# q/k RMS-norm sums moved to split F32R matmuls, with GpSimd sharing the squaring and the attention key/ko slots shifted

A Trainium2 kernel in raw Bass, reviewed for correctness before it was run.

## The reference

~~~python
import math
import jax, jax.numpy as jnp
from jax import lax
import numpy as np
D_MODEL = 2048
BATCH = 1
SEQ = 256
DEPTH = 1
DEC_BATCH = 8
DEC_SEQ = 16
PAST_LEN = 256
CHUNK = 64
N_META = 16
H_ATT = 4
DQK_ATT = 128
DV_ATT = 256
H_M = 4
DQK_M = 128
DV_M = 256
D_FF = 4 * D_MODEL
N_BUCKETS = 32
MAX_DISTANCE = 128
Q_BLOCK = 128
M_BLOCK = 64
EPS = 1e-6
NEG = -1e30
ATT_QK = H_ATT * 2 * DQK_ATT
ATT_V = H_ATT * DV_ATT
M_QK = H_M * DQK_M
M_V = H_M * DV_M
N_IN = 2 * ATT_QK + ATT_V + 2 * M_QK + M_V + 2 * H_M + M_V
kernel_name = 'hymba_diffattn_mlstm_stream_step'
def rms_norm(x, g):
    xf = x.astype(jnp.float32)
    y = xf * lax.rsqrt(jnp.mean(xf * xf, axis=-1, keepdims=True) + EPS)
    return (y * g.astype(jnp.float32)).astype(x.dtype)
def rel_bucket(rel):
    nb = N_BUCKETS // 2
    max_exact = nb // 2
    ret = jnp.where(rel > 0, nb, 0)
    n = jnp.abs(rel)
    nf = jnp.maximum(n, 1).astype(jnp.float32)
    large = max_exact + (jnp.log(nf / max_exact) / math.log(MAX_DISTANCE / max_exact) * (nb - max_exact)).astype(jnp.int32)
    large = jnp.minimum(large, nb - 1)
    return ret + jnp.where(n < max_exact, n, large)
def split_in(z):
    sizes = (ATT_QK, ATT_QK, ATT_V, M_QK, M_QK, M_V, H_M, H_M, M_V)
    idx = [int(c) for c in np.cumsum(sizes)[:-1]]
    return jnp.split(z, idx, axis=-1)
def project(xn, w_in, b_i, b_f, q_norm_g, k_norm_g):
    B, T, _ = xn.shape
    f32 = jnp.float32
    aq, ak, av, mq, mk, mv, mi, mf, mo = split_in(xn @ w_in)
    aq = rms_norm(aq.reshape(B, T, H_ATT, 2, DQK_ATT), q_norm_g)
    ak = rms_norm(ak.reshape(B, T, H_ATT, 2, DQK_ATT), k_norm_g)
    av = av.reshape(B, T, H_ATT, DV_ATT)
    mq = mq.reshape(B, T, H_M, DQK_M).astype(f32)
    mk = mk.reshape(B, T, H_M, DQK_M).astype(f32) * (DQK_M ** -0.5)
    mv = mv.reshape(B, T, H_M, DV_M).astype(f32)
    ig = mi.astype(f32) + b_i.astype(f32)
    lf = jax.nn.log_sigmoid(mf.astype(f32) + b_f.astype(f32))
    og = jax.nn.sigmoid(mo).reshape(B, T, H_M, DV_M)
    return aq, ak, av, mq, mk, mv, ig, lf, og
def diff_lambda(lq1, lk1, lq2, lk2, lam_init):
    f32 = jnp.float32
    return (jnp.exp(jnp.sum(lq1.astype(f32) * lk1.astype(f32)))
            - jnp.exp(jnp.sum(lq2.astype(f32) * lk2.astype(f32))) + lam_init)
def diff_attn_block(q, k, v, qpos, qchunk, kpos, kchunk, rel_bias, lam, lam_init, subln_g):
    s = jnp.einsum('bqhcd,bkhcd->bchqk', q, k, preferred_element_type=jnp.float32) * (DQK_ATT ** -0.5)
    bias = jnp.transpose(rel_bias[rel_bucket(kpos[None, :] - qpos[:, None])], (2, 0, 1))
    s = s + bias.astype(jnp.float32)
    s = jnp.where(kchunk[None, :] <= qchunk[:, None], s, NEG)
    p = jax.nn.softmax(s, axis=-1)
    w = p[:, 0] - lam * p[:, 1]
    o = jnp.einsum('bhqk,bkhd->bqhd', w.astype(v.dtype), v)
    return rms_norm(o, subln_g) * (1.0 - lam_init)
def diff_attn_prompt(q, k, v, pos, chunk, rel_bias, lam, lam_init, subln_g):
    B, L = q.shape[:2]
    nqb = -(-L // Q_BLOCK)
    pad = nqb * Q_BLOCK - L
    qp = jnp.pad(q, ((0, 0), (0, pad), (0, 0), (0, 0), (0, 0)))
    qp = jnp.moveaxis(qp.reshape(B, nqb, Q_BLOCK, H_ATT, 2, DQK_ATT), 1, 0)
    posp = jnp.pad(pos, (0, pad), mode='edge').reshape(nqb, Q_BLOCK)
    chp = jnp.pad(chunk, (0, pad), mode='edge').reshape(nqb, Q_BLOCK)
    def one(args):
        qb, qpb, qcb = args
        return diff_attn_block(qb, k, v, qpb, qcb, pos, chunk, rel_bias, lam, lam_init, subln_g)
    out = lax.map(one, (qp, posp, chp))
    return jnp.moveaxis(out, 0, 1).reshape(B, nqb * Q_BLOCK, H_ATT, DV_ATT)[:, :L]
def mlstm_chunkwise(q, k, v, ig, lf, C0, n0, m0, blk):
    B, L = q.shape[:2]
    nb = L // blk
    def to_blocks(a):
        return jnp.moveaxis(a.reshape((B, nb, blk) + a.shape[2:]), 1, 0)
    xs = tuple(to_blocks(a) for a in (q, k, v, ig, lf))
    causal = jnp.tril(jnp.ones((blk, blk), dtype=bool))
    def step(carry, blkin):
        C, n, m = carry
        qb, kb, vb, ib, fb = blkin
        bh = jnp.moveaxis(jnp.cumsum(fb, axis=1), 1, 2)
        ih = jnp.moveaxis(ib, 1, 2)
        D = bh[:, :, :, None] - bh[:, :, None, :] + ih[:, :, None, :]
        D = jnp.where(causal, D, NEG)
        inter = bh + m[:, :, None]
        mt = jnp.maximum(inter, jnp.max(D, axis=-1))
        A = jnp.exp(D - mt[..., None]) * jnp.einsum('bthd,bshd->bhts', qb, kb)
        iw = jnp.exp(inter - mt)
        num = (jnp.einsum('bhts,bshe->bthe', A, vb)
               + jnp.moveaxis(iw, 1, 2)[..., None] * jnp.einsum('bhed,bthd->bthe', C, qb))
        den = jnp.sum(A, axis=-1) + iw * jnp.einsum('bhd,bthd->bht', n, qb)
        den = jnp.maximum(jnp.abs(den), jnp.exp(-mt))
        h = num / jnp.moveaxis(den, 1, 2)[..., None]
        bl = bh[:, :, -1]
        g = bl[:, :, None] - bh + ih
        m_new = jnp.maximum(bl + m, jnp.max(g, axis=-1))
        sw = jnp.exp(g - m_new[..., None])
        dec = jnp.exp(bl + m - m_new)
        C_new = dec[..., None, None] * C + jnp.einsum('bhs,bshe,bshd->bhed', sw, vb, kb)
        n_new = dec[..., None] * n + jnp.einsum('bhs,bshd->bhd', sw, kb)
        return (C_new, n_new, m_new), h
    (C, n, m), hs = lax.scan(step, (C0, n0, m0), xs)
    h = jnp.moveaxis(hs, 0, 1).reshape(B, L, H_M, DV_M)
    return h, C, n, m
def merge_and_ffn(x, att, hm, og, mnorm_g, w_out, norm2_g, w_up, w_down):
    B, T, _ = x.shape
    hm = rms_norm(hm, mnorm_g.reshape(H_M, DV_M)).astype(x.dtype) * og
    mix = jnp.concatenate([att.reshape(B, T, ATT_V), hm.reshape(B, T, M_V)], axis=-1)
    x = x + mix @ w_out
    u = jax.nn.relu(rms_norm(x, norm2_g) @ w_up)
    return x + jnp.square(u) @ w_down
def setup_inputs(seed: int = 0) -> dict:
    key = jax.random.key(seed)
    ks = jax.random.split(key, 32)
    f32 = jnp.float32
    def nrm(k, shape, s):
        return s * jax.random.normal(k, shape, f32)
    return {
        'x_prompt': nrm(ks[0], (BATCH, SEQ, D_MODEL), 1.0),
        'x_sample': nrm(ks[1], (DEC_BATCH, DEC_SEQ, D_MODEL), 1.0),
        'cache_k': nrm(ks[2], (DEPTH, DEC_BATCH, PAST_LEN, H_ATT, 2 * DQK_ATT), 1.0),
        'cache_v': nrm(ks[3], (DEPTH, DEC_BATCH, PAST_LEN, H_ATT, DV_ATT), 1.0),
        'state_C': nrm(ks[4], (DEPTH, DEC_BATCH, H_M, DV_M, DQK_M), 1.0),
        'state_n': nrm(ks[5], (DEPTH, DEC_BATCH, H_M, DQK_M), 1.0),
        'state_m': nrm(ks[6], (DEPTH, DEC_BATCH, H_M), 1.0),
        'meta_tokens': nrm(ks[7], (N_META, D_MODEL), 1.0),
        'rel_bias': nrm(ks[8], (N_BUCKETS, H_ATT), 0.5),
        'norm1_g': 1.0 + nrm(ks[9], (DEPTH, D_MODEL), 0.02),
        'w_in': nrm(ks[10], (DEPTH, D_MODEL, N_IN), D_MODEL ** -0.5),
        'b_i': nrm(ks[11], (DEPTH, H_M), 0.1),
        'b_f': 3.0 + nrm(ks[12], (DEPTH, H_M), 0.1),
        'q_norm_g': 1.0 + nrm(ks[13], (DEPTH, DQK_ATT), 0.02),
        'k_norm_g': 1.0 + nrm(ks[14], (DEPTH, DQK_ATT), 0.02),
        'lambda_q1': nrm(ks[15], (DEPTH, DQK_ATT), 0.1),
        'lambda_k1': nrm(ks[16], (DEPTH, DQK_ATT), 0.1),
        'lambda_q2': nrm(ks[17], (DEPTH, DQK_ATT), 0.1),
        'lambda_k2': nrm(ks[18], (DEPTH, DQK_ATT), 0.1),
        'subln_g': 1.0 + nrm(ks[19], (DEPTH, DV_ATT), 0.02),
        'mnorm_g': 1.0 + nrm(ks[20], (DEPTH, M_V), 0.02),
        'w_out': nrm(ks[21], (DEPTH, D_MODEL, D_MODEL), D_MODEL ** -0.5),
        'norm2_g': 1.0 + nrm(ks[22], (DEPTH, D_MODEL), 0.02),
        'w_up': nrm(ks[23], (DEPTH, D_MODEL, D_FF), D_MODEL ** -0.5),
        'w_down': nrm(ks[24], (DEPTH, D_FF, D_MODEL), D_FF ** -0.5),
    }
def reference(x_prompt, x_sample, cache_k, cache_v, state_C, state_n, state_m, meta_tokens, rel_bias,
              norm1_g, w_in, b_i, b_f, q_norm_g, k_norm_g, lambda_q1, lambda_k1, lambda_q2, lambda_k2,
              subln_g, mnorm_g, w_out, norm2_g, w_up, w_down):
    f32 = jnp.float32
    B, S, _ = x_prompt.shape
    Bd, Td, _ = x_sample.shape
    Pc = cache_k.shape[2]
    L = S + N_META
    Lp = -(-L // M_BLOCK) * M_BLOCK
    pad = Lp - L
    meta = jnp.broadcast_to(meta_tokens.astype(x_prompt.dtype)[None], (B, N_META, D_MODEL))
    xp = jnp.concatenate([meta, x_prompt], axis=1)
    xs = x_sample
    p_pos = jnp.arange(L, dtype=jnp.int32)
    p_chunk = jnp.where(p_pos < N_META, -1, (p_pos - N_META) // CHUNK)
    s_kpos = jnp.arange(Pc + Td, dtype=jnp.int32)
    s_qpos = s_kpos[Pc:]
    def padt(a, val):
        return jnp.pad(a, ((0, 0), (0, pad)) + ((0, 0),) * (a.ndim - 2), constant_values=val)
    kp, vp, Cp, np_, mp = [], [], [], [], []
    ksl, vsl, Csl, nsl, msl = [], [], [], [], []
    for l in range(DEPTH):
        lam_init = 0.8 - 0.6 * math.exp(-0.3 * l)
        lam = diff_lambda(lambda_q1[l], lambda_k1[l], lambda_q2[l], lambda_k2[l], lam_init)
        aq, ak, av, mq, mk, mv, ig, lf, og = project(rms_norm(xp, norm1_g[l]), w_in[l], b_i[l], b_f[l],
                                                     q_norm_g[l], k_norm_g[l])
        att = diff_attn_prompt(aq, ak, av, p_pos, p_chunk, rel_bias, lam, lam_init, subln_g[l])
        hm, C, n, m = mlstm_chunkwise(padt(mq, 0.0), padt(mk, 0.0), padt(mv, 0.0), padt(ig, NEG), padt(lf, 0.0),
                                      jnp.zeros((B, H_M, DV_M, DQK_M), f32), jnp.zeros((B, H_M, DQK_M), f32),
                                      jnp.zeros((B, H_M), f32), M_BLOCK)
        xp = merge_and_ffn(xp, att, hm[:, :L], og, mnorm_g[l], w_out[l], norm2_g[l], w_up[l], w_down[l])
        kp.append(ak.reshape(B, L, H_ATT, 2 * DQK_ATT))
        vp.append(av)
        Cp.append(C)
        np_.append(n)
        mp.append(m)
        aq, ak, av, mq, mk, mv, ig, lf, og = project(rms_norm(xs, norm1_g[l]), w_in[l], b_i[l], b_f[l],
                                                     q_norm_g[l], k_norm_g[l])
        k_new = ak.reshape(Bd, Td, H_ATT, 2 * DQK_ATT)
        k_all = jnp.concatenate([cache_k[l].astype(k_new.dtype), k_new], axis=1).reshape(Bd, Pc + Td, H_ATT, 2, DQK_ATT)
        v_all = jnp.concatenate([cache_v[l].astype(av.dtype), av], axis=1)
        att = diff_attn_block(aq, k_all, v_all, s_qpos, s_qpos // CHUNK, s_kpos, s_kpos // CHUNK,
                              rel_bias, lam, lam_init, subln_g[l])
        hm, C, n, m = mlstm_chunkwise(mq, mk, mv, ig, lf, state_C[l].astype(f32), state_n[l].astype(f32),
                                      state_m[l].astype(f32), Td)
        xs = merge_and_ffn(xs, att, hm, og, mnorm_g[l], w_out[l], norm2_g[l], w_up[l], w_down[l])
        ksl.append(k_new)
        vsl.append(av)
        Csl.append(C)
        nsl.append(n)
        msl.append(m)
    y_prompt = xp[:, N_META:]
    y_sample = xs
    return (y_prompt, y_sample,
            jnp.stack(kp), jnp.stack(vp), jnp.stack(Cp), jnp.stack(np_), jnp.stack(mp),
            jnp.stack(ksl), jnp.stack(vsl), jnp.stack(Csl), jnp.stack(nsl), jnp.stack(msl))
_drawn_inputs = setup_inputs
def setup_inputs(seed=0):
    import zlib
    import numpy as np
    out = dict(_drawn_inputs(seed))
    spreads = {}
    factors = {'q_norm_g': 4.987, 'k_norm_g': 2.852, 'subln_g': 5.732, 'mnorm_g': 8.0, 'norm2_g': 3.436}
    for name, (base, spread) in spreads.items():
        noise = np.random.default_rng([zlib.crc32(name.encode()), seed]).standard_normal(out[name].shape)
        drawn = base * np.exp(spread * noise) if base else spread * noise
        out[name] = __import__('jax').numpy.asarray(drawn.astype(out[name].dtype))
    for name, factor in factors.items():
        out[name] = (out[name] * factor).astype(out[name].dtype)
    return out
~~~

## The kernel before

This version passed the check below.

Parts that the change does not touch are left out, as marked.

~~~python
import math
from contextlib import ExitStack
import concourse.bass as bass
from concourse import mybir
P = 128
D = 2048
KT = D // P
SEQ, BD, TD, PAST, META = 256, 8, 16, 256, 16
CHUNK = 64
NH, DQ, DV = 4, 128, 256
DFF = 4 * D
NS = BD * TD
NPR = META + SEQ
TOK = NS + NPR
ROWS = (NS, P, P, NPR - 2 * P)
STARTS = (NPR, 0, P, 2 * P)
SAMPLE = slice(NPR, TOK)
LIVE = slice(META, TOK)
TAIL = ROWS[3]
KEYS = PAST + TD
ATTW = NH * 2 * DQ
N_MQ = 2 * ATTW + NH * DV
N_GATE = N_MQ + 2 * NH * DQ + NH * DV
N_MO = N_GATE + 2 * NH
EPS = 1e-6
NEG = -1e30
BUCKETS, MAXDIST = 32, 128
SPAN = 2 * NPR
RELMAX = NPR - 1
LAM_INIT = 0.8 - 0.6 * math.exp(0.0)
ATT_SCALE = DQ ** -0.5
QKEYS = (P + META, NPR)
F32 = mybir.dt.float32
F32R = mybir.dt.float32r
ALU = mybir.AluOpType
ACT = mybir.ActivationFunctionType
T_QK = 0
T_AV = 16
T_M = 24
T_HEADS = 42
T_OUT = 48
T_OUT2 = 56
T_MLP = 64
GROUPS = 4
PER_GROUP = 2 * KT
T_END = T_MLP + GROUPS * PER_GROUP
X_TURNED = (range(8, 12), range(12, 16), (), ())
X_AHEAD, X_LATER = range(0, 6), (range(6, 8), range(8, 12), range(12, 16), ())
X_HALF = (P - META) // 2
# ... lines 50 to 54 left out
        self.of[key] = (bank, n)
        self.count[bank] = n + 1
    def __getitem__(self, key):
        return self.of[key]
STEPS = [x for n in range(BD) for x in (n, ("p", n // 2, n % 2))]
def is_stream(step):
    return isinstance(step, int)
def keys_of(step):
    return KEYS if is_stream(step) else QKEYS[step[2]]
def w_parts(step):
    if is_stream(step):
        return [(0, P), (P, P), (None, P)]
    nk = keys_of(step)
    return [(at, min(P, nk - at)) for at in range(0, nk, P)]
FIRST_PAIR, PER_PAIR, TILE_LATER = 4, 8, 4
KEYS_AT = (-4, -2)
STEP_AT = (("scores", 0), ("exp", 0), ("weights", 0), ("turn", 3), ("out", 4), ("osum", 4), ("oroot", 5), ("oturn", 7))
OUT_STEPS = ("osum", "oroot", "oturn")
HEAD_AT = (("rows", 0), ("decay", 0), ("scores", 1), ("expo", 1), ("ksw", 1), ("states", 2), ("weigh", 3), ("cn", 4),
           ("take0", 4), ("take1", 5), ("take2", 5), ("take3", 6), ("num", 6), ("hsum", 6), ("cp", 7), ("og", 7),
           ("hroot", 8), ("hturn", 11), ("gate", 11))
EXPO_LATE, EXPO_TAIL = 3 * P, 5 * P
DVX = DV + 2
PER_HEAD = 13
FIRST_HEAD = 2
def in_order(steps):
    return sorted(steps, key=lambda s: s[0])
def gate_plan():
    plan = [(n, "gate", n) for n in range(18)]
    plan += [(4, "rb", 0), (9, "rb", 1)]
    plan += [(1, "lamp", 0), (3, "lam", 0)]
    return in_order(plan)
AV_AHEAD = T_M - T_AV - 2
def live_only(t):
    return t < 8 or T_M <= t < T_M + NH or T_M + 16 <= t < T_OUT
def att_plan():
    last = 4 * (T_HEADS - T_M) - 1
    plan = [(1, "mask", 0)]
    plan += [(4 * (j - AV_AHEAD), "av", j) for j in range(AV_AHEAD, 8)] + [(4 * j + 2, "ko", j) for j in range(8)]
    for n, step in enumerate(STEPS):
        s = FIRST_PAIR + PER_PAIR * (n // 2) + TILE_LATER * (n % 2)
        if is_stream(step):
            plan += [(s + KEYS_AT[0], "keys", (step, 0)), (s + KEYS_AT[1], "keys", (step, 1))]
        plan += [(min(s + at, last), what, n) for what, at in STEP_AT]
    return in_order(plan)
def head_plan():
    last = 4 * (T_OUT - T_HEADS - 1)
    plan = [(FIRST_HEAD - 1, "enter", 0), (last + 1, "att_mix", 0), (last + 2, "att_mix", 1)]
    for h in range(NH):
        s = FIRST_HEAD + PER_HEAD * h
        for what, at in HEAD_AT:
            plan.append((s + at, "take", (h, int(what[4:]))) if what.startswith("take") else (s + at, what, h))
        plan.append((max(s + 12, last + 5 + h), "mix", h))
    plan.append((FIRST_HEAD + PER_HEAD * (NH - 1) + 10, "nout", 0))
    return in_order(plan)
GATE_PLAN, ATT_PLAN, HEAD_PLAN = gate_plan(), att_plan(), head_plan()
Y_PLAN = [(r, c) for c in range(4) for r in range(3)]
Y_STARTS = (NPR, META, META + P)
Y_OUT = 2 * len(Y_PLAN)
Y_OUT_SUMMED = 2 * 2 * 4
LAST_IN_BANK = [("nout")] + [(x, *y, NH - 1) for x, y in (("num", (0,)), ("num", (1,)), ("num", (2,)), ("cp", ()),
                                                          ("hT", (0,)), ("hT", (1,)))]
class Side:
# ... lines 118 to 120 left out
    def __call__(self):
        self.slot += 1
        while self.due is not None and self.due <= self.slot:
            self.due = next(self.work, None)
    def finish(self):
# ... lines 126 to 190 left out
def build(nc, x_prompt, x_sample, cache_k, cache_v, state_C, state_n, state_m, meta_tokens, rel_bias, norm1_g,
# ... lines 192 to 194 left out
          k_sample, v_sample, C_sample, n_sample, m_sample):
    ctx = ExitStack()
    uses = plan_banks()
    with ctx:
        def sb(name, shape, dt=F32, scope=None):
            return (scope or ctx).enter_context(nc.sbuf_tensor(name, shape, dt))
        def sem(name):
            return ctx.enter_context(nc.semaphore(name))
        bias_rows = nc.dram_tensor("bias_rows", [NH, P, SPAN], F32).ap()
        mv_mo = nc.dram_tensor("mv_mo", [2 * 2 * NH, P, TOK], F32).ap()
        gate_rows = nc.dram_tensor("gate_rows", [3, NH, TOK], F32).ap()
# ... lines 206 to 209 left out
        a_lo = sb("a_lo", [P, KT, TOK], F32R)
        with ExitStack() as s:
            y_rows = sb("y_rows", [P, 3, D], scope=s)
        zt = sb("zt", [P, 16, TOK])
        z = zt[:].rearrange("p j t -> p (j t)")
        m1 = sb("m1", [P, 8, TOK])
        stage = sb("stage", [P, 4, TOK])
        with ExitStack() as s:
            gz = sb("gz", [P, 4 * NH * DV], scope=s)
        with ExitStack() as s:
            av_rows = sb("av_rows", [P, 4, NH * DV], scope=s)
        C_rows = sb("C_rows", [P, BD, 2, P])
        C_T = sb("C_T", [P, BD, DVX])
        gate8, fpre, ipre, lf, bcum, mrow, arow, crow, emrow, swrow = (
            gz[:, n * TOK:(n + 1) * TOK] for n in range(10))
        iwrow = gate8
        ident = sb("ident", [P, P])
        ones = sb("ones", [P, P])
        rstd_x = sb("rstd_x", [P, TOK])
        o_rows = sb("o_rows", [P, 2, DV])
        ocol = sb("ocol", [P, 2, 6])
        n_sq = sb("n_sq", [P, 2, TOK])
        n_y = sb("n_y", [P, 2, TOK])
        n_t = sb("n_t", [P, TOK])
        g1 = sb("g1", [P, KT])
        g1_rows = sb("g1_rows", [KT, P])
        g2 = sb("g2", [P, KT])
        g_q = sb("g_q", [P, 1])
        g_k = sb("g_k", [P, 1])
        g_sub = sb("g_sub", [P, 2])
        g_m = sb("g_m", [P, NH * 2])
        m0 = sb("m0", [NH, BD])
        m_out = sb("m_out", [NH, BD + 1])
        cols = sb("cols", [P, 2, 4, NH])
        emcol = sb("emcol", [P, 3, NH])
        hc = sb("hc", [P, 9, 3])
# ... lines 246 to 251 left out
        y_st = sb("y_st", [P, 7, 3])
        gate_b = sb("gate_b", [NH, 2])
        relb = sb("relb", [NH * BUCKETS, 1])
        with ExitStack() as s:
            xn = sb("xn", [P, 4, D], scope=s)
            diag = sb("diag", [P, 4, P], scope=s)
            gw_raw = sb("gw_raw", [P, KT * 8 + P], scope=s)
            gw_hi = sb("gw_hi", [P, KT * 8 + P], F32R, scope=s)
            gw_lo = sb("gw_lo", [P, KT * 8 + P], F32R, scope=s)
            rb_b = sb("rb_b", [NH * BUCKETS, P], scope=s)
            oh = sb("oh", [NH * BUCKETS, SPAN], scope=s)
            rb_rows = sb("rb_rows", [P, NH, SPAN], scope=s)
        with ExitStack() as s:
            kc = sb("kc", [P, 2, ATTW], scope=s)
            vc = sb("vc", [P, 2, 2, NH * DV], scope=s)
            kT = sb("kT", [P, 8, PAST], scope=s)
            s_sb = sb("s_sb", [P, 2, KEYS], scope=s)
            w_sb = sb("w_sb", [P, 2, KEYS], scope=s)
            w_new = sb("w_new", [P, 2, P], scope=s)
            wT = sb("wT", [P, 2, 3, P], scope=s)
            bias_s = sb("bias_s", [P, KEYS], scope=s)
            bias_p = sb("bias_p", [P, NH, sum(QKEYS)], scope=s)
            smx = sb("smx", [P, 4, 2], scope=s)
            ko = sb("ko", [P, 4, P], scope=s)
            amask = s_sb
        with ExitStack() as s:
            cB = sb("cB", [P, NH, TOK], scope=s)
            iwB = sb("iwB", [P, NH, NS], scope=s)
            mvo = sb("mvo", [P, 2, 4, TOK], scope=s)
            og_abs = sb("og_abs", [P, 2, TOK], scope=s)
            k_rows = sb("k_rows", [P, 4, P], scope=s)
# ... lines 283 to 298 left out
        acc = [ctx.enter_context(nc.psum_tensor(f"acc{i}", [P, 512], F32)) for i in range(2)]
        ssb = ctx.enter_context(nc.psum_tensor("ssb", [P, 512], F32))
        bank = [ctx.enter_context(nc.psum_tensor(f"bank{i}", [P, 512], F32)) for i in range(5)]
        bank.append(ssb)
        raw_landed = [sem(f"raw_landed{i}") for i in range(4)]
        hi_ready, lo_ready, w_used = sem("hi_ready"), sem("lo_ready"), sem("w_used")
        acc_free = sem("acc_free")
        full = [sem(f"bank_full{i}") for i in range(6)]
        free = [sem(f"bank_free{i}") for i in range(6)]
# ... lines 308 to 312 left out
        def fill(e, key):
# ... lines 314 to 316 left out
            return bank[b]
        def filled(ins, key):
            ins.then_inc(full[uses[key][0]], 1)
        def take(e, key):
# ... lines 321 to 325 left out
        def read_out(e, *keys):
            for key in keys:
                b, n = uses[key]
                e.wait_ge(free[b], n + 1)
        def done(e, *keys):
            for key in keys:
                b, n = uses[key]
# ... lines 333 to 358 left out
        def split_lo(e, pair, j, after=None):
            for q in range(4):
                slot = 2 * j + q // 2
                e.wait_ge(hi_ready, 8 * pair + 4 * j + q + 1)
                e.tensor_tensor(w_lo[:, q], raw[:, slot, 4 * (q % 2):4 * (q % 2) + 4, :],
                                w_hi[:, q].bitcast(F32), ALU.subtract).then_inc(lo_ready, 1)
                if after:
                    after(q)
        def mm_tile(e, pair, j, hi, lo, before=None, after=None, at=slice(0, TOK), used=None):
            for q in range(4):
                out = acc[j][:, at]
                if q == 0 and not (isinstance(pair, int) and pair == 0):
                    e.wait_ge(acc_free, (2 * pair + j if used is None else used) - 1)
                e.wait_ge(lo_ready, 8 * pair + 4 * j + q + 1)
                if before:
# ... lines 374 to 388 left out
        def mm_out(e, t, after=None):
            half, c = out_at(t)
            def free(k, r):
                if half == 0 and c == 0:
                    if r < 2:
                        e.wait_ge(acc_free, T_OUT - 1 + r)
                    else:
                        read_out(e, ("o", STEPS[-1]))
# ... lines 397 to 426 left out
        def x2_due(t, q):
            if t == T_MLP:
                return [(), (12, 13, 14, 15), (), ()][q]
            n = 4 * (t - T_OUT2 - 2) + q - 1
            return (4 * (n // 8) + n % 8,) if 0 <= n < 24 and n % 8 < 4 else ()
        def x2_bank(k):
            if k == KT - 1:
                return bank[1]
            return down_banks[k // 4 % 2][k % 4 % 3]
        def mm_down(e, g, c2, half, tail=False):
            def products(kq, q, r):
                k = 4 * kq + q
# ... lines 439 to 441 left out
                out, rows = down_banks[half][r][:], slice(Y_STARTS[r], Y_STARTS[r] + P)
                e.matmul(out, a_hi[:, k, rows], hi_w, start=k == 0, stop=False, skip_group_check=True)
                e.matmul(out, a_hi[:, k, rows], lo_w, start=False, stop=False, skip_group_check=True)
                last = e.matmul(out, a_lo[:, k, rows], hi_w, start=False, stop=k == KT - 1, skip_group_check=True)
                if k == KT - 1 and r < 2:
                    last.then_inc(S("y_summed"), 1)
                if r == 2:
                    last.then_inc(w_used, 1)
            for kq in range(4):
                pair, j = g * KT + 4 * c2 + (T_MLP // 2 + KT // 2 + 2 * half + kq // 2), kq % 2
                for qs in ((0, 1, 2, 3),) if tail and kq == 3 else ((0,), (1,), (2,), (3,)):
                    e.wait_ge(lo_ready, 8 * pair + 4 * j + qs[-1] + 1)
                    e.wait_ge(S("u_lo_made"), KT * g + (4 * kq + qs[-1] + 3))
# ... lines 455 to 459 left out
        n_mean, n_root = stage[:, 0:2], stage[:, 2:4]
        def pair_cols(u):
            return LIVE if u < 4 else slice(0, TOK)
        @block.gpsimd
        def _(e):
            def dma(out, in_, name):
                return e.dma_start(out, in_).then_inc(S(name), 16)
            e.memset(ident[:], 0.0).then_inc(S("consts"), 1)
            e.memset(ones[:], 1.0).then_inc(S("consts"), 1)
            e.wait_ge(S("consts"), 2)
            e.affine_select(out=ident[:], in_=ident[:], compare_op=ALU.not_equal, fill=1.0, base=0,
                            pattern=[[-1, P]], channel_multiplier=1).then_inc(S("consts"), 1)
            dma(xn[0:META, 1], meta_tokens, "x_small")
            dma(xn[0:TAIL, 3], x_prompt[0, 2 * P - META:SEQ], "x_small")
            e.memset(gw_raw[:, KT * 8:], 0.0).then_inc(S("gw_padded"), 1)
            e.wait_ge(S("x_in3"), 16 * 4)
            with nc.allow_non_contiguous_dma("small parameters, one element per partition"):
                dma(gw_raw[:, 0:KT * 8].rearrange("p (k n) -> p k n", n=8),
                    w_in[0, :, N_GATE:N_MO].rearrange("(k p) n -> p k n", p=P), "gw_in")
                dma(g2[:], norm2_g[0].rearrange("(k p) -> p k", p=P), "params")
                dma(g_q[:], q_norm_g.rearrange("o p -> p o"), "params")
                dma(g_k[:], k_norm_g.rearrange("o p -> p o"), "params")
                dma(g_sub[:], subln_g[0].rearrange("(k p) -> p k", p=P), "params")
                dma(g_m[:], mnorm_g[0].rearrange("(k p) -> p k", p=P), "params")
                for n, l in enumerate((lambda_q1, lambda_k1, lambda_q2, lambda_k2)):
                    dma(lamv[:, n:n + 1], l.rearrange("o p -> p o"), "params")
                for h in range(NH):
                    dma(relb[BUCKETS * h:BUCKETS * (h + 1)], rel_bias[:, h:h + 1], "params")
                dma(gate_b[:, 0:1], b_i.rearrange("o h -> h o"), "params")
                dma(gate_b[:, 1:2], b_f.rearrange("o h -> h o"), "params")
                dma(m0[:], state_m[0].rearrange("b h -> h b"), "params")
# ... lines 491 to 505 left out
                                                        ap=[[SPAN - 1, 32], [1, KEYS]]), "bias_in")
                for i in range(2):
                    dma(bias_p[:, h, i * QKEYS[0]:i * QKEYS[0] + QKEYS[i]],
                        bass.AP(tensor=bias_rows.tensor, offset=at - META - P * i,
                                ap=[[SPAN - 1, P], [1, QKEYS[i]]]), "bias_in")
            dma(amask[:], attn_mask.rearrange("i p k -> p i k"), "bias_in")
            for b in range(2):
                dma(vc[:, b], cache_v[0, b].rearrange("(a p) h n -> p a (h n)", p=P), f"vc_in{b}")
            e.wait_ge(S("rows_exp"), 3)
            dma(gate_rows[0], crow[0:NH], "rows_out")
            dma(gate_rows[2, :, 0:NS], iwrow[0:NH, 0:NS], "rows_out")
            e.wait_ge(S("m_out_made"), 2)
            with nc.allow_non_contiguous_dma("small"):
                dma(m_sample[0].rearrange("b h -> h b"), m_out[:, 0:BD], "m_stored")
                dma(m_prompt[0].rearrange("o h -> h o"), m_out[:, BD:BD + 1], "m_stored")
            read_out(e, *[("av", j) for j in range(8)])
            dma(v_sample[0].rearrange("b t h n -> (b t) (h n)"), av_rows[:, 0], "v_stored")
            vp = v_prompt[0, 0].rearrange("t h n -> t (h n)")
            dma(vp[0:2 * P].rearrange("(r p) n -> p r n", p=P), av_rows[:, 1:3], "v_stored")
            dma(vp[2 * P:NPR], av_rows[0:TAIL, 3], "v_stored")
            for b in range(1, BD):
                done(e, ("kT", b - 1, 3))
                dma(kc[:], cache_k[0, b].rearrange("(a p) h n -> p a (h n)", p=P), "kc_in")
                if b >= 2:
                    done(e, ("o", b - 2))
                    dma(vc[:, b % 2], cache_v[0, b].rearrange("(a p) h n -> p a (h n)", p=P), f"vc_in{b % 2}")
            e.wait_ge(S("w_made"), len(STEPS))
            e.wait_ge(S("ko_out"), 48 * 8)
            done(e, ("o", STEPS[-1]))
            e.wait_ge(S("v_stored"), 48)
            e.wait_ge(S("rows_out"), 32)
# ... lines 537 to 573 left out
            with e.Fori(0, GROUPS) as g:
                with e.Fori(0, KT // 2) as i:
                    for j in range(2):
                        e.wait_ge(S("u_hi_made"), KT * g + 2 * i + j + 1)
                        e.tensor_tensor(a_lo[:, bass.ds(2 * i + j, 1), LIVE], n_sq[:, j:j + 1, LIVE],
                                        a_hi[:, bass.ds(2 * i + j, 1), LIVE].bitcast(F32),
                                        ALU.subtract).then_inc(S("u_lo_made"), 1)
            for n, (r, c) in enumerate(Y_PLAN[:-3]):
                e.wait_ge(S("y_added"), Y_OUT + 12 * (GROUPS - 1) + n + 1)
# ... lines 583 to 591 left out
        def _(e):
# ... lines 593 to 603 left out
            def spill(tile):
                if T_M + 8 <= tile < T_OUT:
                    e.wait_ge(acc_free, tile + 1)
                    e.dma_start(mv_mo[tile - T_M - 8], stage[:, tile % 2]).then_inc(S(f"spilled{tile % 2}"), 16)
            def load_x(c):
# ... lines 609 to 638 left out
        def _(e):
# ... lines 640 to 654 left out
            def square_rows(r):
                e.activation(gz[0:ROWS[r], 0:D], xn[0:ROWS[r], r], ACT.Square,
                             accum_out=st4[0:ROWS[r], 0, r:r + 1]).then_inc(S("x_squared"), 1)
                e.wait_ge(S("x_squared"), r + 1)
# ... lines 659 to 675 left out
                        e.activation(crow[0:NH], lf[0:NH], ACT.Exp, scale=-1.0).then_inc(S("f_exp"), 1)
                        e.wait_ge(S("f_exp"), 1)
                        e.activation(arow[0:NH], crow[0:NH], ACT.Ln, bias=1.0).then_inc(S("f_ln"), 1)
                    elif (what, n) == ("gate", 13):
                        e.wait_ge(S("rows_ready"), 1)
                        e.activation(emrow[0:NH], mrow[0:NH], ACT.Exp, scale=-1.0).then_inc(S("rows_exp"), 1)
                        e.activation(swrow[0:NH], swrow[0:NH], ACT.Exp).then_inc(S("rows_exp"), 1)
                        e.activation(iwrow[0:NH, 0:NS], iwrow[0:NH, 0:NS], ACT.Exp).then_inc(S("rows_exp"), 1)
            side = Side(gate_work())
            for t in range(2, 8):
                split_hi(e, (t + 1) // 2, (t + 1) % 2, after=lambda q: side())
            side.finish()
            with e.Fori(4, T_AV // 2) as p:
                split_hi(e, p, 1)
                split_hi(e, p + 1, 0)
            def qk_norm(t, q):
                u = t - T_AV
                cols = pair_cols(u)
                if q == 0:
                    if u:
                        done(e, ("n", u - 1, 1))
                    e.activation(n_sq[:, :, cols], zt[:, 2 * u:2 * u + 2, cols], ACT.Square).then_inc(S("n_squared"), 1)
                elif q == 2:
                    read_out(e, ("n", u, 0), ("n", u, 1))
                    e.activation(n_root[:, :, cols], n_mean[:, :, cols], ACT.Ln).then_inc(S("n_logged"), 1)
                    e.wait_ge(S("n_logged"), u + 1)
                    if u:
                        e.wait_ge(S("n_done"), u)
                    e.activation(n_y[:, :, cols], n_root[:, :, cols], ACT.Exp, scale=-0.5).then_inc(S("n_rooted"), 1)
                    e.wait_ge(S("n_rooted"), u + 1)
                    e.activation(n_root[:, :, cols], n_y[:, :, cols], ACT.Square).then_inc(S("n_y2"), 1)
            for t in range(T_AV, T_M):
                split_hi(e, (t + 1) // 2, (t + 1) % 2, after=lambda q: qk_norm(t, q))
            def att_work():
                for slot, what, n in ATT_PLAN:
                    yield slot
                    step = STEPS[n] if what in ("exp", "turn", *OUT_STEPS) else None
                    if what == "ko":
                        b = take(e, ("ko", n))
                        if n == 0:
                            e.wait_ge(S("kc_in"), 16)
                        else:
                            e.wait_ge(S("ko_out"), 48 * n)
                        e.activation(ko[:, 0:3].rearrange("p r n -> p (r n)"), b[:, 0:3 * P], ACT.Copy)
                        taken(e.activation(ko[0:TAIL, 3], b[0:TAIL, 3 * P:4 * P], ACT.Copy), ("ko", n))
                        read_out(e, ("ko", n))
                        kp, cs = k_prompt[0, 0].rearrange("t h n -> t (h n)"), slice(n * P, (n + 1) * P)
                        e.dma_start(k_sample[0].rearrange("b t h n -> (b t) (h n)")[:, cs],
                                    ko[:, 0]).then_inc(S("ko_out"), 16)
                        e.dma_start(kp[0:2 * P, cs].rearrange("(r p) n -> p r n", p=P),
                                    ko[:, 1:3]).then_inc(S("ko_out"), 16)
                        e.dma_start(kp[2 * P:NPR, cs], ko[0:TAIL, 3]).then_inc(S("ko_out"), 16)
                    elif what == "keys":
                        i = 2 * n[1]
                        k = take(e, ("kT", n[0], i))
                        if n[0]:
                            done(e, ("s", n[0] - 1, 1))
                        taken(e.activation(kT[:, 2 * i:2 * i + 2].rearrange("p c k -> p (c k)"), k[:], ACT.Copy),
                              ("kT", n[0], i))
# ... lines 735 to 741 left out
                    elif what == "turn":
                        w = take(e, ("w", step))
                        if n >= 2:
                            done(e, ("o", STEPS[n - 2]))
                        parts = w_parts(step)
                        wide = [x for x in parts if x[1] == P]
# ... lines 748 to 787 left out
            def head_work():
                for slot, what, h in HEAD_PLAN:
# ... lines 790 to 851 left out
                    elif what == "att_mix":
                        e.wait_ge(w_used, 4 * (T_OUT - 1) + h + 1)
                        read_out(e, *[("oT", a) for a in STEPS])
                        for k in range(4 * h, 4 * h + 4):
                            e.activation(a_hi[:, k, LIVE], zt[:, k, LIVE], ACT.Copy).then_inc(S("mix_hi_made"), 1)
            side = Side(head_work())
            for t in range(T_HEADS, T_OUT2):
# ... lines 859 to 878 left out
            def first_up(q):
                new_x(T_MLP, q)
                if q == 3:
# ... lines 882 to 884 left out
                    e.activation(y_st[:, 4], y_st[:, 3], ACT.Exp, scale=-0.5).then_inc(S("y_rooted"), 1)
            def split_up(g, first=False):
                e.wait_ge(w_used, 4 * PER_GROUP * g + 4 * T_MLP)
                def pair(i, after):
                    for j in range(2):
                        split_hi(e, g * KT + i + (T_MLP // 2 + j), 1 - j, after=after if j == 0 else None)
                        e.wait_ge(S("u_made"), KT * g + 2 * i + j + 1)
                        at = bass.ds(2 * i + j, 1)
                        e.activation(a_hi[:, at, LIVE], n_sq[:, j:j + 1, LIVE], ACT.Copy).then_inc(S("u_hi_made"), 1)
                if first:
                    pair(0, first_up)
# ... lines 896 to 913 left out
        def _(e):
            tt, ts, stt = e.tensor_tensor, e.tensor_scalar, e.scalar_tensor_tensor
            e.memset(st4[:, 0], 1.0).then_inc(S("st_set"), 1)
            e.memset(zt[:, 0:8, 0:META], 0.0).then_inc(S("z_set"), 1)
            b = take(e, "g1")
            taken(e.tensor_copy(g1[:], b[:, 0:KT]), "g1")
# ... lines 920 to 944 left out
            e.wait_ge(S("gw_hi_made"), 1)
            tt(gw_lo[:], gw_raw[:], gw_hi[:].bitcast(F32), ALU.subtract).then_inc(S("gw_lo_made"), 1)
            b = take(e, "rstd")
            taken(e.tensor_copy(rstd_x[:], b[:, 0:TOK]), "rstd")
            read_out(e, "rstd")
            def scaled(p, j, out, scale=None, at=slice(0, TOK)):
# ... lines 951 to 954 left out
                else:
                    ins = stt(out[:, :, at], a, scale, r, ALU.mult, ALU.mult)
                ins.then_inc(acc_free, 1)
            scaled(0, 0, zt[:, 0:1], at=LIVE)
            split_lo(e, 1, 0)
# ... lines 960 to 1015 left out
            def gate_work():
                for slot, what, n in GATE_PLAN:
# ... lines 1018 to 1024 left out
                    elif what == "lam":
                        read_out(e, "lam")
                        stt(nlam[:], lame[:, 1:2], -LAM_INIT, lame[:, 0:1], ALU.add,
                            ALU.subtract).then_inc(S("lam_ready"), 1)
                    elif what == "rb":
                        for h in range(NH):
# ... lines 1031 to 1045 left out
            def qk_norm(t, q):
# ... lines 1047 to 1055 left out
                elif q == 3:
# ... lines 1057 to 1059 left out
                    e.wait_ge(S("n_nwt"), 2 * u + 1)
                    stt(n_y[:, :, cols], n_root[:, :, cols], 1.5, n_y[:, :, cols], ALU.add, ALU.mult).then_inc(S("n_nwt"), 1)
                    e.wait_ge(S("n_nwt"), 2 * u + 2)
                    pair = zt[:, 2 * u:2 * u + 2, cols]
                    stt(pair, pair, (g_q if u < 4 else g_k)[:, 0:1], n_y[:, :, cols], ALU.mult,
                        ALU.mult).then_inc(S("n_done"), 1)
            def take_av(n):
# ... lines 1067 to 1069 left out
                taken(e.tensor_copy(av_rows[0:TAIL, 3, cs], b[0:TAIL, 3 * P:4 * P]), ("av", n))
            e.wait_ge(acc_free, T_AV)
            e.wait_ge(S("rows_out"), 32)
            read_out(e, "gcols")
# ... lines 1074 to 1281 left out
            def head_work():
                for slot, what, h in HEAD_PLAN:
# ... lines 1284 to 1287 left out
                    elif what == "att_mix":
                        for k in range(4 * h, 4 * h + 4):
                            e.wait_ge(S("mix_hi_made"), k + 1)
                            tt(a_lo[:, k, LIVE], zt[:, k, LIVE], a_hi[:, k, LIVE].bitcast(F32),
                               ALU.subtract).then_inc(S("mix_lo_made"), 1)
                    elif what == "rows":
                        b = take(e, ("kn", h))
# ... lines 1295 to 1312 left out
                    elif what == "og":
                        e.wait_ge(S("og_step"), 3 * h + 3)
                        stt(vo[:, 2:4], vo[:, 2:4], 0.0, og_abs[:], ALU.min, ALU.subtract).then_inc(S("og_log"), 1)
                    elif what == "gate":
                        e.wait_ge(S("og_made"), h + 1)
# ... lines 1318 to 1322 left out
                    elif what == "mix":
                        read_out(e, ("hT", 0, h), ("hT", 1, h))
                        for x in range(2):
                            k = 8 + 2 * h + x
                            e.wait_ge(S("mix_hi_made"), k + 1)
                            tt(a_lo[:, k, LIVE], m1[:, h + 4 * x, LIVE], a_hi[:, k, LIVE].bitcast(F32),
                               ALU.subtract).then_inc(S("mix_lo_made"), 1)
                    elif what == "nout":
                        b = take(e, "nout")
# ... lines 1332 to 1335 left out
            def new_x(t, q):
                for k in x2_due(t, q):
                    e.wait_ge(S("x2_hi_made"), k + 1)
                    stt(x2g_lo[:, k, LIVE], x2_bank(k)[:, LIVE], g2[:, k:k + 1], x2g_hi[:, k, LIVE].bitcast(F32),
                        ALU.mult, ALU.subtract).then_inc(S("x2_lo_made"), 1)
            for t in range(T_OUT2, T_MLP):
                def after(q):
# ... lines 1343 to 1348 left out
            def first_up(q):
# ... lines 1350 to 1355 left out
                elif q == 3:
# ... lines 1357 to 1366 left out
                    e.wait_ge(S("rstd2_ready"), 1)
            def up(g, first=False):
                def pair(i, after):
                    for j in range(2):
                        t = KT * g + 2 * i + j
                        split_lo(e, g * KT + i + (T_MLP // 2 + j), 1 - j, after=after if j == 0 else None)
                        tile_done(e, g * KT + i + T_MLP // 2, j)
                        tt(n_t[:, LIVE], acc[j][:, LIVE], rstd_x[:, LIVE], ALU.mult).then_inc(acc_free, 1)
                        e.wait_ge(acc_free, KT * g + 2 * i + (T_OUT + j + 1))
                        e.wait_ge(S("u_lo_made"), t + 1)
                        stt(n_sq[:, j, LIVE], n_t[:, LIVE], 0.0, n_t[:, LIVE], ALU.max,
# ... lines 1378 to 1411 left out
        def _(e):
            def mm(out, lhsT, rhs, start, stop):
                return e.matmul(out, lhsT, rhs, start=start, stop=stop, skip_group_check=True)
            def turn(key, blocks):
# ... lines 1416 to 1439 left out
            for r in range(4):
                last = mm(b[:, STARTS[r]:STARTS[r] + ROWS[r]], ones[:], diag[:, r, 0:ROWS[r]], True, True)
            filled(last, "rstd")
            e.wait_ge(S("gw_lo_made"), 1)
            b = fill(e, "gates")
            for k in range(KT):
                mm(b[:, 0:TOK], gw_hi[:, 8 * k:8 * k + P], a_hi[:, k], k == 0, False)
                mm(b[:, 0:TOK], gw_hi[:, 8 * k:8 * k + P], a_lo[:, k], False, False)
                last = mm(b[:, 0:TOK], gw_lo[:, 8 * k:8 * k + P], a_hi[:, k], False, k == KT - 1)
            filled(last, "gates")
            def gate_work():
                for slot, what, n in GATE_PLAN:
                    yield slot
                    if what == "lam":
                        e.wait_ge(S("lam_prod"), 1)
                        b = fill(e, "lam")
                        filled(mm(b[:, 0:2], ones[:], lamp[:], True, True), "lam")
                    elif what == "rb":
                        e.wait_ge(S("rb_b_made"), 1)
                        for h in range(NH):
                            rows = slice(BUCKETS * h, BUCKETS * (h + 1))
                            b = fill(e, ("rb", h, n))
                            filled(mm(b[:, 0:NPR], rb_b[rows], oh[rows, NPR * n:NPR * (n + 1)], True, True), ("rb", h, n))
                    elif n == 17:
                        e.wait_ge(S("rows_exp"), 3)
# ... lines 1465 to 1467 left out
                        for a, row in enumerate((arow, swrow)):
                            for r in range(4):
                                last = e.transpose(b[0:ROWS[r], 4 * (4 * a + r):4 * (4 * a + r) + NH],
                                                   row[0:NH, STARTS[r]:STARTS[r] + ROWS[r]], ident[0:NH, 0:NH])
                        filled(last, "gcols")
            side = Side(gate_work())
            for t in range(2, 8):
                mm_tile(e, t // 2, t % 2, a_hi, a_lo, at=LIVE, after=lambda q: side())
            side.finish()
            with e.Fori(4, T_AV // 2) as p:
                for j in range(2):
                    mm_tile(e, p, j, a_hi, a_lo)
            def qk_sums(t, q):
                u = t - T_AV
                if q == 0 and u >= 2:
                    turn_av(u - 2)
                elif q == 1:
                    e.wait_ge(S("n_squared"), u + 1)
                    for x in range(2):
                        b = fill(e, ("n", u, x))
                        filled(mm(b[:, pair_cols(u)], ones[:], n_sq[:, x, pair_cols(u)], True, True), ("n", u, x))
            def turn_av(n):
                e.wait_ge(acc_free, T_AV + n + 1)
                turn_rows(("av", n), m1[:, n])
            def turn_rows(key, tile):
                b = fill(e, key)
                for at, src in row_blocks(tile):
                    last = e.transpose(b[0:src.shape[1], at:at + P], src, ident[:])
                filled(last, key)
            for t in range(T_AV, T_M):
                mm_tile(e, t // 2, t % 2, a_hi, a_lo, after=lambda q: qk_sums(t, q))
            def scores(n, b):
                if is_stream(b):
                    read_out(e, *[("kT", b, i) for i in range(4)])
                for c in range(2):
                    s_ = fill(e, ("s", b, c))
                    if is_stream(b):
                        q0 = NPR + b * TD
                        for h in range(NH):
                            hc = 2 * h + c
                            q = z[:, hc * TOK + q0:hc * TOK + q0 + 32]
                            out = s_[32 * h:32 * h + 32]
                            mm(out[:, 0:PAST], q, kT[:, hc], True, True)
                            last = mm(out[:, PAST:KEYS], q, zt[:, 8 + hc, q0:q0 + TD], True, True)
                    else:
                        _, h, i = b
                        hc, q0 = 2 * h + c, META + i * P
                        last = mm(s_[:, 0:QKEYS[i]], zt[:, hc, q0:q0 + P], zt[:, 8 + hc, 0:QKEYS[i]], True, True)
                    filled(last, ("s", b, c))
            def turn_weights(n, b):
                e.wait_ge(S("w_made"), n + 1)
                w = fill(e, ("w", b))
                for x, (at, width) in enumerate(w_parts(b)):
                    src = w_new[:, b % 2] if at is None else w_sb[:, n % 2, at:at + width]
                    last = e.transpose(w[0:width, x * P:(x + 1) * P], src, ident[:])
                filled(last, ("w", b))
            def out(n, b):
                o = fill(e, ("o", b))
# ... lines 1526 to 1615 left out
            def head_work():
                for slot, what, h in HEAD_PLAN:
                    yield slot
                    if what == "enter":
                        e.wait_ge(acc_free, T_M + 8)
                        e.wait_ge(S("ml_in"), 16 * 5)
                        turn("nT", [(0, n_in[:])])
# ... lines 1623 to 1722 left out
INS = ['x_prompt', 'x_sample', 'cache_k', 'cache_v', 'state_C', 'state_n', 'state_m', 'meta_tokens', 'rel_bias',
       'norm1_g', 'w_in', 'b_i', 'b_f', 'q_norm_g', 'k_norm_g', 'lambda_q1', 'lambda_k1', 'lambda_q2', 'lambda_k2',
       'subln_g', 'mnorm_g', 'w_out', 'norm2_g', 'w_up', 'w_down']
OUTS = [(1, SEQ, D), (BD, TD, D), (1, 1, NPR, NH, 2 * DQ), (1, 1, NPR, NH, DV), (1, 1, NH, DV, DQ),
        (1, 1, NH, DQ), (1, 1, NH), (1, BD, TD, NH, 2 * DQ), (1, BD, TD, NH, DV), (1, BD, NH, DV, DQ),
        (1, BD, NH, DQ), (1, BD, NH)]
def kernel(**inputs):
# ... lines 1730 to 1737 left out
    for name, a in given.items():
        arrays[f"in_{name}"] = a
        args.append(nc.dram_tensor(f"in_{name}", a.shape, mybir.dt.from_np(a.dtype), kind="ExternalInput").ap())
    for i, shape in enumerate(OUTS):
        args.append(nc.dram_tensor(f"out_{i}", shape, F32, kind="ExternalOutput").ap())
# ... lines 1743 to 1746 left out
~~~

## The change

The sum of squares for the q/k norm used a plain fp32 matmul of `ones` by `n_sq`. It becomes two F32R matmuls against an exact `ones_r`: a rounded high part `n_hi` from ScalarE, and the remainder `n_lo` that GpSimd forms from its own fp32 squares. The square for the next pair is issued one step early so that TensorE does not wait for it. The new buffers sit under `kT`, which is not needed until attention, and the second key step and the `ko` steps move one slot later to spread the work.

~~~diff
--- before.py
+++ after.py
@@ -66,9 +66,9 @@
         return [(0, P), (P, P), (None, P)]
     nk = keys_of(step)
     return [(at, min(P, nk - at)) for at in range(0, nk, P)]
 FIRST_PAIR, PER_PAIR, TILE_LATER = 4, 8, 4
-KEYS_AT = (-4, -2)
+KEYS_AT = (-4, -1)
 STEP_AT = (("scores", 0), ("exp", 0), ("weights", 0), ("turn", 3), ("out", 4), ("osum", 4), ("oroot", 5), ("oturn", 7))
 OUT_STEPS = ("osum", "oroot", "oturn")
 HEAD_AT = (("rows", 0), ("decay", 0), ("scores", 1), ("expo", 1), ("ksw", 1), ("states", 2), ("weigh", 3), ("cn", 4),
            ("take0", 4), ("take1", 5), ("take2", 5), ("take3", 6), ("num", 6), ("hsum", 6), ("cp", 7), ("og", 7),
@@ -89,9 +89,9 @@
     return t < 8 or T_M <= t < T_M + NH or T_M + 16 <= t < T_OUT
 def att_plan():
     last = 4 * (T_HEADS - T_M) - 1
     plan = [(1, "mask", 0)]
-    plan += [(4 * (j - AV_AHEAD), "av", j) for j in range(AV_AHEAD, 8)] + [(4 * j + 2, "ko", j) for j in range(8)]
+    plan += [(4 * (j - AV_AHEAD), "av", j) for j in range(AV_AHEAD, 8)] + [(4 * j + 3, "ko", j) for j in range(8)]
     for n, step in enumerate(STEPS):
         s = FIRST_PAIR + PER_PAIR * (n // 2) + TILE_LATER * (n % 2)
         if is_stream(step):
             plan += [(s + KEYS_AT[0], "keys", (step, 0)), (s + KEYS_AT[1], "keys", (step, 1))]
@@ -224,8 +224,9 @@
             gz[:, n * TOK:(n + 1) * TOK] for n in range(10))
         iwrow = gate8
         ident = sb("ident", [P, P])
         ones = sb("ones", [P, P])
+        ones_r = sb("ones_r", [P, P], F32R)
         rstd_x = sb("rstd_x", [P, TOK])
         o_rows = sb("o_rows", [P, 2, DV])
         ocol = sb("ocol", [P, 2, 6])
         n_sq = sb("n_sq", [P, 2, TOK])
@@ -263,8 +264,11 @@
             rb_rows = sb("rb_rows", [P, NH, SPAN], scope=s)
         with ExitStack() as s:
             kc = sb("kc", [P, 2, ATTW], scope=s)
             vc = sb("vc", [P, 2, 2, NH * DV], scope=s)
+            with ExitStack() as s_n:
+                n_hi = sb("n_hi", [P, 2, TOK], F32R, scope=s_n)
+                n_lo = sb("n_lo", [P, 2, TOK], F32R, scope=s_n)
             kT = sb("kT", [P, 8, PAST], scope=s)
             s_sb = sb("s_sb", [P, 2, KEYS], scope=s)
             w_sb = sb("w_sb", [P, 2, KEYS], scope=s)
             w_new = sb("w_new", [P, 2, P], scope=s)
@@ -471,8 +475,9 @@
                             pattern=[[-1, P]], channel_multiplier=1).then_inc(S("consts"), 1)
             dma(xn[0:META, 1], meta_tokens, "x_small")
             dma(xn[0:TAIL, 3], x_prompt[0, 2 * P - META:SEQ], "x_small")
             e.memset(gw_raw[:, KT * 8:], 0.0).then_inc(S("gw_padded"), 1)
+            e.tensor_copy(ones_r[:], ones[:]).then_inc(S("ones_r_made"), 1)
             e.wait_ge(S("x_in3"), 16 * 4)
             with nc.allow_non_contiguous_dma("small parameters, one element per partition"):
                 dma(gw_raw[:, 0:KT * 8].rearrange("p (k n) -> p k n", n=8),
                     w_in[0, :, N_GATE:N_MO].rearrange("(k p) n -> p k n", p=P), "gw_in")
@@ -517,8 +522,21 @@
             e.wait_ge(S("m_out_made"), 2)
             with nc.allow_non_contiguous_dma("small"):
                 dma(m_sample[0].rearrange("b h -> h b"), m_out[:, 0:BD], "m_stored")
                 dma(m_prompt[0].rearrange("o h -> h o"), m_out[:, BD:BD + 1], "m_stored")
+            for u in range(8):
+                cols = pair_cols(u)
+                e.wait_ge(acc_free, 2 * u + 2)
+                for x in range(2):
+                    z2 = zt[:, 2 * u + x, cols]
+                    e.tensor_tensor(n_sq[:, x, cols], z2, z2, ALU.mult).then_inc(S("n_sq_made"), 1)
+                e.wait_ge(S("n_squared"), u + 1)
+                for x in range(2):
+                    e.wait_ge(S("n_sq_made"), 2 * u + x + 1)
+                    if u:
+                        done(e, ("n", u - 1, x))
+                    e.tensor_tensor(n_lo[:, x, cols], n_sq[:, x, cols], n_hi[:, x, cols].bitcast(F32),
+                                    ALU.subtract).then_inc(S("n_low"), 1)
             read_out(e, *[("av", j) for j in range(8)])
             dma(v_sample[0].rearrange("b t h n -> (b t) (h n)"), av_rows[:, 0], "v_stored")
             vp = v_prompt[0, 0].rearrange("t h n -> t (h n)")
             dma(vp[0:2 * P].rearrange("(r p) n -> p r n", p=P), av_rows[:, 1:3], "v_stored")
@@ -687,15 +705,17 @@
             side.finish()
             with e.Fori(4, T_AV // 2) as p:
                 split_hi(e, p, 1)
                 split_hi(e, p + 1, 0)
+            def n_square(u):
+                cols = pair_cols(u)
+                e.activation(n_hi[:, :, cols], zt[:, 2 * u:2 * u + 2, cols], ACT.Square).then_inc(S("n_squared"), 1)
             def qk_norm(t, q):
                 u = t - T_AV
                 cols = pair_cols(u)
-                if q == 0:
-                    if u:
-                        done(e, ("n", u - 1, 1))
-                    e.activation(n_sq[:, :, cols], zt[:, 2 * u:2 * u + 2, cols], ACT.Square).then_inc(S("n_squared"), 1)
+                if q == 3 and u + 1 < 8:
+                    done(e, ("n", u, 1))
+                    n_square(u + 1)
                 elif q == 2:
                     read_out(e, ("n", u, 0), ("n", u, 1))
                     e.activation(n_root[:, :, cols], n_mean[:, :, cols], ACT.Ln).then_inc(S("n_logged"), 1)
                     e.wait_ge(S("n_logged"), u + 1)
@@ -703,8 +723,9 @@
                         e.wait_ge(S("n_done"), u)
                     e.activation(n_y[:, :, cols], n_root[:, :, cols], ACT.Exp, scale=-0.5).then_inc(S("n_rooted"), 1)
                     e.wait_ge(S("n_rooted"), u + 1)
                     e.activation(n_root[:, :, cols], n_y[:, :, cols], ACT.Square).then_inc(S("n_y2"), 1)
+            n_square(0)
             for t in range(T_AV, T_M):
                 split_hi(e, (t + 1) // 2, (t + 1) % 2, after=lambda q: qk_norm(t, q))
             def att_work():
                 for slot, what, n in ATT_PLAN:
@@ -1481,12 +1502,13 @@
                 u = t - T_AV
                 if q == 0 and u >= 2:
                     turn_av(u - 2)
                 elif q == 1:
-                    e.wait_ge(S("n_squared"), u + 1)
                     for x in range(2):
+                        e.wait_ge(S("n_low"), 2 * u + x + 1)
                         b = fill(e, ("n", u, x))
-                        filled(mm(b[:, pair_cols(u)], ones[:], n_sq[:, x, pair_cols(u)], True, True), ("n", u, x))
+                        mm(b[:, pair_cols(u)], ones_r[:], n_hi[:, x, pair_cols(u)], True, False)
+                        filled(mm(b[:, pair_cols(u)], ones_r[:], n_lo[:, x, pair_cols(u)], False, True), ("n", u, x))
             def turn_av(n):
                 e.wait_ge(acc_free, T_AV + n + 1)
                 turn_rows(("av", n), m1[:, n])
             def turn_rows(key, tile):
~~~

## The check

The check is the build for the chip, then a run in the instruction-level simulator with its race detector on. The run must end, and the outputs must be finite and agree with the reference within bounds. The ways it can end:

A. it passes
B. a data race: two accesses to the same memory (SBUF, PSUM or DRAM) that nothing orders, a PSUM bank conflict among them
C. a semaphore race: a wait that different increments can meet, or an increment or clear that is not ordered with a wait and can change what the wait sees
D. deadlock or hang: instructions wait on each other for ever, whether the build finds the cycle, the simulator stops, or the run times out
E. NaN or inf turns up in an output or on the way
F. wrong values: finite, but they differ from the reference by more than the check allows
G. a read of memory that was never written or still holds another tile's data, or an access out of bounds
H. the build refuses the kernel: no space, an operand or instruction that the hardware rules do not allow, or a check of the builder such as low-precision accumulation
I. the chip stops the program with an error

## The review, before the run

**`n_hi` / `n_lo` storage.** TOK is 400, so each buffer takes 3200 bytes and the pair takes 6400. That fits inside the 8192 bytes of `kT` allocated after `s_n` closes, so later offsets in that scope do not move.
- Underneath lies `xn[:, 3]` (offset 24576), which is dead after the first tiles.
- `kT` is first written after ScalarE and VectorE take `("kT", 0, i)`. TensorE fills those after its `("n", 7, x)` matmuls, and those waited on `n_low`. Ordered.

**`n_hi`.** ScalarE writes it and GpSimd reads it after `wait_ge(S("n_squared"), u + 1)`. TensorE reads it after `n_low`, which carries that order on. The rewrite for u+1 waits `done(e, ("n", u, 1))`, which follows both the TensorE reads and the GpSimd read. Safe.

**`n_lo`.** The RAW to TensorE goes through `n_low` at 2u+x+1. The rewrite waits `done(e, ("n", u - 1, x))`. Safe.

**`n_sq`.** Now only GpSimd writes and reads it in this phase. The RAW has its own wait on `n_sq_made`. The write for u+1 follows the reads for u with no semaphore, a same-engine WAR. Each Q7 core serves its own partitions in order, so the read precedes the write. This rests on program order alone and deserves the least trust.

**`ones_r`.** `ones_r_made` is incremented but never waited on. TensorE first reads `ones_r` after `n_low`, which a much later GpSimd instruction increments. In-order completion on GpSimd therefore covers the copy. The kernel already relies on this elsewhere: the first `ko` activation has no increment of its own. The source `ones` is ready because of `wait_ge(S("consts"), 2)`.

**`zt`.** GpSimd waits `acc_free` at 2u+2, so tiles 2u and 2u+1 are written. ScalarE's early `n_square(0)` follows the split of tile 16. That split should wait on `w_used` of tile 15, and TensorE reached tile 15 only after `acc_free` ≥ 14. VectorE's in-place normalization of a pair comes after TensorE's sum, hence after both readers.

**Counts.**
- `n_squared`: 1 + 7 = 8 increments, waits up to 8.
- `n_sq_made` and `n_low`: 16 each, waits up to 16.
- Each has one incrementing engine.

**Deadlock.** `n_square(u+1)` runs at step u, q 3, after that step's `read_out` of `("n", u, x)`. TensorE needs it at step u+1, q 1. Everything it waits on is earlier work.
- GpSimd reaches its loop after `rows_exp` and `m_out_made`. The sources of `m_out` should be the rows in `gz`, which `av_rows` overwrites, so this should come before the phase.
- The `rows_out` DMA that VectorE waits for is issued ahead of the loop.
- The `v_stored` and `kc` work now behind the loop is needed only later.

**Plan shift.** Slot 8k+3 now holds `ko` (up to k = 3), the previous stream step's `oturn`, the previous prompt step's `turn`, then the second keys. The visible engine code walks one `ATT_PLAN`, and the bank counts should follow it, so fills and takes keep one order. Scores at the next slot still call `read_out` on all four `kT` parts. `kc` reload still waits `("kT", b - 1, 3)`.

**PSUM.** The high matmul has start True and the low one start False, back to back in the same columns of one bank. No other start falls between them. `filled` is on the second.

**Numerics and initialization.** 1.0 is exact in F32R. `n_lo` is computed against the rounded `n_hi`, so it also absorbs any ScalarE Square difference. For u < 4 all accesses use LIVE, written and read alike.

**Build.** Subtracting on GpSimd into F32R already exists for `a_lo`. `ones_r` adds 512 bytes per partition permanently. A count of the visible buffers, with hidden ones guessed, comes near 207 KiB of the roughly 208 KiB that the Trainium skill's SBUF page calls usable. That is tight but appears to fit.

Chances: A 70%, B 12%, C 2%, D 4%, E 1%, F 3%, G 2%, H 5%, I 1%.

Forecast: A.

## The result

The version failed with a data race.

~~~text
RaceCondition: Single-core race (core 0)
WRITE(n_sq) without proper synchronization with prior op READ(n_sq) which is Pool instruction #61, but this WRITE is only synchronized with Pool instructions through #60.
Prior Instruction I-144 :  PL TensorTensor wait:S[n_sq_made]>=1 out=[dt.float32r@n_lo_set+16:[[800, 128], [1, 384]]] in=[dt.float32@n_sq_set+16:[[800, 128], [1, 384]], dt.float32@n_hi_set+16:[[800, 128], [1, 384]]] op=AluOpType.subtract  update:S[n_low]++1
Current Instruction I-148 :  PL TensorTensor wait:S[acc_free]>=4 out=[dt.float32@n_sq_set+16:[[800, 128], [1, 384]]] in=[dt.float32@zt_set+816:[[6400, 128], [1, 384]], dt.float32@zt_set+816:[[6400, 128], [1, 384]]] op=AluOpType.mult  update:S[n_sq_made]++1
~~~

## The repair

A later version passed the same check. Against the failing version:

~~~diff
--- before.py
+++ after.py
@@ -520,18 +520,20 @@
             dma(gate_rows[0], crow[0:NH], "rows_out")
             dma(gate_rows[2, :, 0:NS], iwrow[0:NH, 0:NS], "rows_out")
             e.wait_ge(S("m_out_made"), 2)
             with nc.allow_non_contiguous_dma("small"):
                 dma(m_sample[0].rearrange("b h -> h b"), m_out[:, 0:BD], "m_stored")
                 dma(m_prompt[0].rearrange("o h -> h o"), m_out[:, BD:BD + 1], "m_stored")
             for u in range(8):
                 cols = pair_cols(u)
                 e.wait_ge(acc_free, 2 * u + 2)
+                if u:
+                    e.wait_ge(S("n_low"), 2 * u)
                 for x in range(2):
                     z2 = zt[:, 2 * u + x, cols]
                     e.tensor_tensor(n_sq[:, x, cols], z2, z2, ALU.mult).then_inc(S("n_sq_made"), 1)
                 e.wait_ge(S("n_squared"), u + 1)
                 for x in range(2):
                     e.wait_ge(S("n_sq_made"), 2 * u + x + 1)
                     if u:
                         done(e, ("n", u - 1, x))
                     e.tensor_tensor(n_lo[:, x, cols], n_sq[:, x, cols], n_hi[:, x, cols].bitcast(F32),
~~~

## Why

**The fault.** In the new GpSimd loop, both products of trip u write `n_sq`, and both subtractions of the same trip read it. The next trip writes the same columns again:

`e.tensor_tensor(n_sq[:, x, cols], z2, z2, ALU.mult).then_inc(S("n_sq_made"), 1)`

The only wait in the trip ahead of those writes is `e.wait_ge(acc_free, 2 * u + 2)`. VectorE increments `acc_free` when it has taken a projection tile, so the wait says nothing about the subtractions. No wait at this point tells GpSimd that its own reads have finished.

**The message, decoded.**
- The prior instruction waits `S[n_sq_made]>=1`. From `2 * u + x + 1` this is u = 0, x = 0. It reads `n_sq` at offset 16, which is column META of block 0.
- The current instruction waits `S[acc_free]>=4`, so u = 1. It reads `zt` at 816 = 2·400 + 16, which is tile 2, so x = 0. It writes `n_sq` at offset 16.

So the first product of trip 1 overwrites what the first subtraction of trip 0 read.

**Why "#60" and not "#61".** In code order trip 0 is product 0, product 1, subtraction 0, subtraction 1. Subtraction 0 is #61 by the message. The last GpSimd semaphore that GpSimd itself waits on in trip 0 is `n_sq_made` at 2, which is product 1, the instruction just before subtraction 0. That matches #60. The detector accepts order that a wait establishes, and here it did not accept queue order alone.

**Why the other waits do not help.** `done(e, ("n", u - 1, x))` would imply the old subtraction, because TensorE waits `n_low` before that matmul. But it stands after the products of trip u. The `n_squared` wait stands after them too. At the products of trip u, these waits from the previous trip reach back only to trip u−2. By the code, the same gap exists for x = 1 and for every later trip; the tool stopped at the first.

In the earlier version ScalarE wrote `n_sq` and TensorE read it, with `done(e, ("n", u - 1, 1))` before the rewrite. The change moved writer and reader to GpSimd. The `done` guards moved to `n_hi` and `n_lo`, and `n_sq` was left without one.

**The repair.** Two lines do all of it:

`if u:`
`    e.wait_ge(S("n_low"), 2 * u)`

`n_low` rises by two per trip and only GpSimd raises it. The value 2u therefore means that both subtractions of all trips before u have completed, and one wait covers both products. It adds no cycle: the awaited subtractions come earlier in the same queue, and the waits ahead of them (`acc_free`, `n_squared` up to u, `n_sq_made` and, from u = 2, the matmuls of pair u−2) stood there already. It creates a real completion order, so it does more than quiet the report.

**Not involved.** The moved `ko` and `KEYS_AT` slots, `ones_r`, the placement of `n_hi` and `n_lo`, the early `n_square` and the two-pass matmul are all unchanged in the passing version. The unwaited `ones_r_made` is likewise harmless to the check, since TensorE waits on `n_low`, a later GpSimd instruction.

**Not settled.** Moving the `done` waits above the products should also close the gap, by the same chain; not run. Whether stale or overwritten values ever appeared is not shown, because the detector stopped the run.

## On a chip

Probably only the checker objects, though no chip run is shown. The Trainium skill's GPSIMD Engine Reference says a core starts the next Pool instruction once it has finished its share of the current one, and it warns about partitions that a different core wrote; here both instructions cover the same 128 partitions, so each core would overwrite only what it has itself read. That page does not expressly state the write-after-read case as safe.

## The review in hindsight

The review found the exact pair and then cleared it: "The write for u+1 follows the reads for u with no semaphore, a same-engine WAR. Each Q7 core serves its own partitions in order, so the read precedes the write." It named this the place of least trust, gave B 12%, and forecast A. The unchecked assumption was that the race detector grants program order on one engine.

The code hinted against that. GpSimd waits on its own compute instructions twice in the printed code: `e.wait_ge(S("consts"), 2)` before `affine_select`, and `e.wait_ge(S("n_sq_made"), 2 * u + x + 1)` inside this very loop. ScalarE does the same with `n_rooted`. These waits are for reads after writes, so they do not settle the write-after-read case, but where an engine waits for its own product before reading it, a rewrite needs the same question asked.

The `ones_r` argument was sound, and the repaired version passed with that part unchanged. But it rests on a wait for a later instruction of the same engine covering an earlier one. No such wait stood between the subtraction and the next product. Asking which wait on GpSimd covers `n_low` 1 before the product of trip 1 gives none: after that subtraction come only `n_sq_made` 2, raised by an earlier product, and `acc_free` 4, which VectorE raises.

## What to carry to other kernels

When a buffer's writer and reader both move onto one engine, write out the reuse edge across loop trips and find the semaphore wait that proves the old read finished. In this run the race detector counted Pool instructions only up to the last one that a wait had covered, so queue order did not close a same-engine write-after-read on GpSimd. Check also where the wait stands: a guard later in the trip, after the rewrite, does not order that rewrite. A suspicion closed only by an argument about the hardware may still be open for the checker.
